# A change to a kernel

A Trainium2 kernel in raw Bass. Each change is traced through the code before it is run; then its result is given, and at the end why.

## The inputs

From the reference program:

~~~python
D_MODEL = 1024
BATCH = 1
SEQ = 256
DEPTH = 2
H_A = 8
DH_A = 128
D_CQ = 256
ROT_A = DH_A // 4
H_IDX = 8
D_IDX = 64
ROT_IDX = D_IDX // 4
TOPK_MAX = 256
Q_BLOCK = 128
ROPE_THETA = 500000.0
MAX_POS_OFFSET = 1024
N_R = 64
H_R = D_MODEL // N_R
D_R = H_R * N_R
LORA_W = 64
LORA_A = 64
LORA_V = 32
LORA_G = 128
GN_EPS = 64e-5
D_FF = ((8 * D_MODEL // 3 + 127) // 128) * 128
CONV_W = 3
LN_EPS = 1e-5
ATT_SIZES = (D_CQ, DH_A, DH_A, D_IDX, H_IDX)
RWKV_SIZES = (D_R, D_R, D_R, LORA_W, LORA_A, LORA_G)
N_ATT = sum(ATT_SIZES)
N_GATE = 2 * D_MODEL
N_RWKV = sum(RWKV_SIZES)
N_IN0 = N_ATT + N_GATE + N_RWKV
N_IN = N_IN0 + LORA_V
kernel_name = 'hybrid_dsa_rwkv7_deepnorm_trunk'
~~~

The reference program's inputs, by name, type and shape:

~~~text
x: float32 [1, 256, 1024]
positions: int32 [1, 256]
w_in0: float32 [1024, 5960]
w_in_rest: float32 [1, 1024, 5992]
b_gate: float32 [2, 2048]
g_cq: float32 [2, 256]
w_uq: float32 [2, 256, 1024]
w_iq: float32 [2, 256, 512]
g_ik: float32 [2, 64]
b_ik: float32 [2, 64]
w_oa: float32 [2, 1024, 1024]
mu_rwkv: float32 [2, 3328]
mu_vres: float32 [1, 32]
w0: float32 [2, 1024]
w2: float32 [2, 64, 1024]
a0: float32 [2, 1024]
a2: float32 [2, 64, 1024]
v0: float32 [1, 1024]
v2: float32 [1, 32, 1024]
g2: float32 [2, 128, 1024]
k_k: float32 [2, 1024]
k_a: float32 [2, 1024]
r_k: float32 [2, 16, 64]
g_lnx: float32 [2, 1024]
b_lnx: float32 [2, 1024]
w_ob: float32 [2, 1024, 1024]
w_out: float32 [2, 1024, 1024]
ln1_g: float32 [2, 1024]
ln1_b: float32 [2, 1024]
w_up: float32 [2, 1024, 5632]
conv_w: float32 [2, 3, 2816]
conv_b: float32 [2, 2816]
w_down: float32 [2, 2816, 1024]
ln2_g: float32 [2, 1024]
ln2_b: float32 [2, 1024]
~~~

## The kernel

This version passes the check below. Parts that the changes do not touch are left out, as marked.

~~~python
import math
from contextlib import ExitStack
import numpy as np
import concourse.bass as bass
from concourse import mybir
F32 = mybir.dt.float32
F32R = mybir.dt.float32r
I32 = mybir.dt.int32
U32 = mybir.dt.uint32
ALU = mybir.AluOpType
ACT = mybir.ActivationFunctionType
AX = mybir.AxisListType.X
P = 128
D = 1024
T = 256
DEPTH = 2
# ... lines 17 to 35 left out
CH = 64
NCH = T // CH
GROUPS = 4
GB = KB // GROUPS
NU = GB * NCH
NEG = -1e30
TAKEN = -3e38
# ... lines 43 to 55 stand in the diff
    return [-GAPS] * FIRST_MIDS + [GAPS * g + gap_of(g, i) for g in range(GROUPS)
                                   for i in range(1, 4 * len(round_pairs(g)), 2)]
def round_pairs(g):
    if g + 1 == GROUPS:
        return gates_of(g) + [("oa", i) for i in range(OA_EARLY)]
    return [("rkv", 3 * (g + 1) + t) for t in RKV_ORDER] + gates_of(g)
def gates_of(g):
    start = GATES_FIRST + sum(GATES_CHUNKS[:g])
    return [("gate", i) for i in range(start, start + GATES_CHUNKS[g])]
def pairs_done(g, lev=None, c=None):
# ... lines 66 to 85 left out
def scores_order(layer):
    k0, k1, v0, v1 = rkv_slots(0)[2:]
    fill = [("vres", 0)] * (layer > 0) + [k0, k1, v0]
# ... lines 89 to 115 left out
LEVELS = 6
BLOCKED = 3
HB = CH // 2
class Steps:
    def __init__(self, sem, names):
        self.sem, self.names, self.value, self.next = sem, names, {}, 0
        for r, steps in enumerate(names):
            for name in steps:
                self.value[r, name] = len(self.value) + 1
    def __call__(self, r, name):
        return self.sem, self.value[r, name]
    def inc(self, r, name):
        self.next += 1
        assert self.value[r, name] == self.next, (r, name, self.value[r, name], self.next)
        return self.sem, 1
def trunk(nc, x_in, pos_in, stream, lora_in, cpar_in, rpar_in, const_in, masks_in, out, x_dram, v_dram):
    ctx = ExitStack()
    with ctx:
        def sb(name, shape, dt=F32):
            return ctx.enter_context(nc.sbuf_tensor(name, shape, dt))
# ... lines 136 to 141 left out
        def sem(name):
            return ctx.enter_context(nc.semaphore(name))
        ps = ctx.enter_context(nc.psum_tensor("ps", [P, 8, 512], F32))
        def bank(n):
            return ps[:, n, :]
        def units(n):
# ... lines 148 to 153 stand in the diff
        def step64(n):
            return ps[:, n, 0:GB * CH].rearrange("p (b s) -> p b s", s=CH)
        def tok(n):
            return ps[:, n, :].rearrange("p (b t) -> p b t", t=T)
# ... lines 158 to 184 left out
        lg = scratch[:, 0:768]
# ... lines 186 to 195 left out
        tha, kkn = tha_kkn[:, 0, :, :], tha_kkn[:, 1, :, :]
        dA, dB, tmp = sb("dA", [P, GB, T]), sb("dB", [P, GB, T]), sb("tmp", [P, GB, T])
# ... lines 198 to 207 left out
        ak, rk = ak_rk[:, :, 0, :], ak_rk[:, :, 1, :]
        W, bt = W_bt[:, 0, :, :], W_bt[:, 1, :, :]
        kt, Vc = kt_V[:, 0, :, :], kt_V[:, 1, :, :]
        X, Y = X_Y[:, 0, :, :], X_Y[:, 1, :, :]
# ... lines 212 to 214 left out
        akV = sq
        Zs, Qs, S = sb("Zs", [P, GB, CH]), sb("Qs", [P, GB, CH]), sb("S", [P, 2, GB, CH])
        Sa = sb("Sa", [P, GB, CH])
        diag = [t[:, :, :].rearrange("p a b -> p (a b)") for t in (Zs, Qs)]
        ktV = sb("ktV", [P, (NCH - 1) * GB, CH])
        pend = sb("pend", [P, 2, GB, NCH])
        yt = sb("yt", [P, NU, CH])
# ... lines 222 to 268 left out
        def q64(h):
            return slice(64 * h, 64 * h + 64)
        def block_rows(h, i):
            return slice(64 * h + HB * i, 64 * h + HB * i + HB)
        def block_cols(i):
            return slice(HB * i, HB * i + HB)
        HEADS = (q64(0), q64(1))
        OTHER = (q64(1), q64(0))
        R = DEPTH * GROUPS
# ... lines 278 to 324 left out
        dve_dense = Steps(sem("dve_dense"), [sum([[n] if n[0] in shifted + ("oa", "ob") else
# ... lines 326 to 329 left out
        def by_layer(name, steps):
            return Steps(sem(name), [steps] * DEPTH)
        def by_round(name, steps):
            return Steps(sem(name), [steps] * R)
# ... lines 334 to 355 left out
        dve_x = Steps(sem("dve_x"), [[f"mix{i}" for i in range(4)] + [w + n for w in "AB" for n in norm_steps(l, w)]
# ... lines 357 to 359 left out
        act_lora = Steps(sem("act_lora"), [[f"w{i}" for i in lora_blocks(l)] + ["tanh"] + [f"x{i}" for i in lora_blocks(l)]
                                           for l in L2])
        dve_lora = Steps(sem("dve_lora"), [["w0", "x0", "x1", "w1"] + ["w2", "x2"] * (l > 0) for l in L2])
# ... lines 363 to 365 left out
        act_att = Steps(sem("act_att"), [["p", "ssq", "cqT", "kT", "qi", "qiT"]
# ... lines 367 to 371 left out
        dve_att = Steps(sem("dve_att"), [["wi", "kst", "kmv"] + rope("rk") + ["cq", "kic", "ki"] + rope("rki") + rope("rqi")
# ... lines 373 to 375 left out
                                         + sum([[f"causal{t}"] + sum([[f"max{t}{i}", f"rep{t}{i}"] for i in range(8)], [])
                                                + [f"sel{t}", f"selb{t}", f"keep{t}"] for t in range(TT)], [])
                                         + sum([[f"lh{g}", f"lg{g}", f"mx{g}", f"rc{g}", f"pn{g}"] for g in range(GROUPS)], [])
                                         for l in L2])
        pool_att = by_layer("pool_att", ["eps", "rs"])
        pe_prep = Steps(sem("pe_prep"), [(["ss", "zw", "za"] if r % GROUPS else ["zw", "za", "ss"]) + (["zv"] if r >= GROUPS else []) + ["rnT", "rnx"]
                                         for r in range(R)])
        act_prep = Steps(sem("act_prep"), [["kk2", "thw", "tha", "P", "Pp", "iP", "kt"]
                                           + (["thv"] if r >= GROUPS else []) for r in range(R)])
        dve_prep = Steps(sem("dve_prep"), [(["ss"] if r % GROUPS else []) + ["s", "cum", "cp"]
                                           + (["rnT", "pend"] if r % GROUPS else ["pend", "ss", "rnT"]) + [ "kkn", "k2", "kb", "arc", "bneg", "kp"]
# ... lines 387 to 404 stand in the diff
                           + sum([[f"Z{c}", f"T{c}"][0:2 if c < NCH - 1 else 1] * (c > 0) + [f"S{c}a", f"S{c}"] * (c < NCH - 1)
                                  for c in range(NCH)], []))
        dve_y = by_round("dve_y", ["y", "m", "m2", "yc", "v8", "yr", "yb1", "yb"])
        pool_y = by_round("pool_y", ["rstd"])
        block = ctx.enter_context(nc.Block())
        @block.sync
        def _(sp):
# ... lines 412 to 421 left out
            def refill(n, k, wait, value):
                sp.wait_ge(wait, value)
                src = stream[n] if isinstance(n, int) else stream[bass.ds(n, 1)].rearrange("a p d -> p (a d)")
                sp.dma_start(ring[:, k, :], src).then_inc(landed[k], 16)
# ... lines 426 to 438 left out
            while n < len(SLOTS):
# ... lines 440 to 445 left out
                wait = dve_split.sem if split else slot_used
# ... lines 447 to 462 left out
        def _(pool):
            def small_rows(l):
                if l:
                    pool.wait_ge(*pe_bonus(GROUPS * l - 1, "zg"))
                    pool.wait_ge(*pe_prep(GROUPS * l - 1, "za"))
# ... lines 468 to 519 left out
        def _(pe):
# ... lines 521 to 577 left out
            def turned_half(l, w, t):
# ... lines 579 to 585 left out
                for i in range(4):
                    for b in range(2):
                        dst = tok(banks[i])[:, b, t * P:t * P + P]
                        src = x_tok[:, t, (2 * i + b) * P:(2 * i + b + 1) * P]
                        if w == "T" and l == 0:
                            mm = pe.transpose(dst, src, ident)
                        else:
                            mm = pe.matmul(dst, src, diag[t], start=True, stop=True)
                    if w == "T":
                        mm.then_inc(*pe_x.inc(l, f"T{t}{i}"))
                    elif t:
                        mm.then_inc(*pe_x.inc(l, f"U{i}"))
            def prep_1(r):
                l, g = divmod(r, GROUPS)
                if g == 0:
                    pe.wait_ge(*dve_lora(l, "w0"))
                    pe.wait_ge(*dve_lora(l, "x0"))
                    pe.wait_ge(*act_att(l, "qT"))
                else:
                    pe.wait_ge(*act_att(l, f"o{g - 1}"))
                for b in range(GB):
# ... lines 607 to 622 stand in the diff
                    mm.then_inc(*pe_prep.inc(r, "zv"))
            def prep_ss(r):
                l, g = divmod(r, GROUPS)
# ... lines 626 to 632 stand in the diff
                        j = 2 * (TT * b + t)
                        mm = pe.matmul(bank(4)[:, j:j + 2], tmp[:, b, t * P:t * P + P], C["hsel"], start=True, stop=True)
                mm.then_inc(*pe_prep.inc(r, "ss"))
            def prep_rnT(r):
                pe.wait_ge(*pool_prep(r, "rn"))
                pe.transpose(bank(4)[0:8, 128:256], rn[:, :], ident).then_inc(*pe_prep.inc(r, "rnT"))
            def prep_rnx(r):
                pe.wait_ge(*dve_prep(r, "rnT"))
                for b in range(GB):
                    for t in range(TT):
                        j = TT * b + t
                        mm = pe.matmul(tok(4)[:, b, t * P:t * P + P], C["rowsel"][0:8, j * P:j * P + P], rnT[:, :],
                                       start=True, stop=True)
# ... lines 646 to 662 stand in the diff
                    mm = product(tok(7)[:, b, :], (lw_hi[1][:, c], lw_lo[:, 1, c]), (lx_hi[:, 1, :], lx_lo[:, 1, :]), True, True)
                mm.then_inc(*pe_bonus.inc(r, "zg"))
            def att_logits(l, g):
                r = GROUPS * l + g
                pe.wait_ge(*act_wkv(r, "tokB"))
# ... lines 668 to 671 left out
                mm.then_inc(*pe_att.inc(l, f"lg{g}"))
# ... lines 673 to 682 left out
            def att_values(l, g):
                pe.wait_ge(*act_att(l, f"pT{g}"))
# ... lines 685 to 695 left out
            def crossed(dst, left, right, u, start=True, stop=True):
                for q, o in zip(HEADS, OTHER):
                    mm = pe.matmul(dst[o], left[q, u, :], right[q], start=start, stop=stop)
                return mm
            def per_block(dst, left, right, u, right_of=block_cols):
                for i in range(2):
                    for h in range(2):
                        q = block_rows(h, i)
                        mm = pe.matmul(dst[q, 0:HB], left[q, u, block_cols(i)], right[q, u, right_of(i)], start=True, stop=True)
                return mm
            def across(dst, left, right, u, i, left_cols, right_cols):
                for h in range(2):
# ... lines 708 to 713 stand in the diff
                return mm
            def turned_unit(dst, src, u, to=HEADS):
                for q, o in zip(HEADS, to):
                    mm = pe.matmul(dst[o, u, :], src[q, u, :], ident[q, q], start=True, stop=True)
                return mm
            def turned(dst, src, to=HEADS):
                for u in range(NU):
                    mm = turned_unit(dst, src, u, to)
                return mm
            def wkv(r, fill):
                l, g = divmod(r, GROUPS)
                bc = lambda c: [NCH * b + c for b in range(GB)]
                fill(0)
                pe.wait_ge(*dve_prep(r, "bneg"))
# ... lines 728 to 734 stand in the diff
                pe.wait_ge(*dve_prep(r, "kp"))
                if g:
                    pe.wait_ge(*dve_y(r - 1, "y"))
                for u in range(NU):
                    gram_b = per_head(units(2)[:, u, :], b_of, rhs[:, u, :], u)
                    if u == NU - 1:
                        gram_b.then_inc(*pe_wkv.inc(r, "gramB"))
                    for q, o in zip(HEADS, OTHER):
                        gram_k = pe.matmul(units(4)[o, u, :], k_of[q, u, :], rhs[q, u, :], start=True, stop=True)
                gram_k.then_inc(*pe_wkv.inc(r, "gramK"))
                pe.wait_ge(*(dve_prep(r, "v") if l else dve_dense(l, ("rkv", 3 * g + 2))))
                for u in range(NU):
                    tok_v = turned_unit(unit64(6), by_unit(vs_own), u, OTHER)
                    if u == NU - 1:
                        tok_v.then_inc(*pe_wkv.inc(r, "V"))
                    tok_b = turned_unit(unit64(7), b_of, u)
                tok_b.then_inc(*pe_wkv.inc(r, "tokB"))
                for n in (1, 2, 3):
                    fill(n)
                pe.wait_ge(*dve_wkv(r, "nTrb"))
                for k in range(2):
                    for u in range(4 * k, 4 * k + 4):
                        w = per_head(half64("W", k)[:, u - 4 * k, :], nT, X[:, u, :], u)
                        if u == 4 * k + 3:
                            w.then_inc(*pe_wkv.inc(r, f"W1{k}"))
                        if u == 0:
                            pe.wait_ge(*dve_wkv(r, "akrk"))
                        side = turned_unit(unit64(5), k_of, u, OTHER)
                    if k == 0:
                        fill(4)
                side.then_inc(*pe_wkv.inc(r, "tokK"))
                pe.wait_ge(*act_wkv(r, "tokB"))
                for k in range(2):
                    pe.wait_ge(*act_wkv(r, f"W1{k}"))
                    for u in range(4 * k, 4 * k + 4):
                        xw = per_head(half64("XW", k)[:, u - 4 * k, :], Y, W[:, u, :], u)
                        if u == 4 * k + 3:
                            xw.then_inc(*pe_wkv.inc(r, f"XW1{k}"))
                        side = swapped(unit64(4)[:, u, :], ak[:, u, :], Vc[:, u, :])
                    if k == 0:
                        fill(5)
                side.then_inc(*pe_wkv.inc(r, "akV"))
                step_units = sum([bc(c) for c in range(NCH - 1)], [])
# ... lines 778 to 783 stand in the diff
                                w = per_head(dst, nT, X[:, u, :], u)
                            elif lev < LEVELS - 1:
                                w = per_block(dst, nT, X, u)
                            else:
# ... lines 788 to 801 stand in the diff
                        for u in range(4 * k, 4 * k + 4):
# ... lines 803 to 825 stand in the diff
                    s_old = S[:, (c + 1) % 2, :, :]
                    y = [unit64(5)[:, u, :] for u in bc(c)]
                    if c:
                        for b, u in enumerate(bc(c)):
                            mm = per_head(step64(2)[:, b, :], a_of, s_old[:, b, :], u)
                            if b == GB - 1:
                                mm.then_inc(*pe_wkv.inc(r, f"Z{c}"))
# ... lines 833 to 839 stand in the diff
                    if g + 1 < GROUPS and c == 0:
                        prep_v(r + 1)
                        prep_rnT(r + 1)
                    pe.wait_ge(*act_wkv(r, f"Q{c}"))
                    for b, u in enumerate(bc(c)):
                        if c < NCH - 1:
                            mm = per_head(step64(2)[:, b, :], bt, Qs[:, b, :], u)
                            if b == GB - 1:
                                mm.then_inc(*pe_wkv.inc(r, f"S{c}"))
                        mm = crossed(y[b], rb, Qs[:, b, :], u, start=(c == 0), stop=(c == 0 or b == GB - 1))
                    mm.then_inc(*pe_wkv.inc(r, f"y{c}"))
# ... lines 851 to 853 left out
            for l in L2:
# ... lines 855 to 911 left out
                def queries(j):
                    w = slot(l, "uq", j)
                    if j:
                        pe.wait_ge(*act_att(l, "kT"))
# ... lines 916 to 926 left out
                def scores_of(i):
                    pe.wait_ge(*act_att(l, "qiT" if i < 2 else f"s{i - 2}"))
# ... lines 929 to 959 left out
                r0 = GROUPS * l
                first = sum([pair_pieces(l, ("gate", i), xT) for i in range(GATES_FIRST)], [])
                for k, ps_ in enumerate(([], [prep_1], [prep_ss, prep_v], [prep_rnT], [prep_rnx])):
                    for p in ps_:
                        p(r0)
# ... lines 965 to 967 left out
                    piece()
                for g in range(GROUPS):
                    gaps = {n: [] for n in range(GAPS)}
# ... lines 971 to 979 stand in the diff
                    gaps[VALUES].append(lambda: att_values(l, g))
                    def fill(n):
                        for p in gaps[n]:
                            p()
                    wkv(r0 + g, fill)
# ... lines 985 to 987 left out
                y_back(r0 + GROUPS - 1)
# ... lines 989 to 1028 left out
        def _(act):
            def shift_scaled(l, n, dst, blocks):
                act.wait_ge(*pair_done(l, n))
                src = tok(pair_at[l, n] % 2)
# ... lines 1033 to 1053 left out
            def gate(l, i):
                act.wait_ge(*pair_done(l, ("gate", i)))
                src = tok(pair_at[l, ("gate", i)] % 2)
# ... lines 1057 to 1060 left out
            def xT_out(l):
                banks = x_banks(l, "T")
                for t in range(TT):
                    for i in (0, 2) if t else range(4):
                        act.wait_ge(*pe_x(l, f"T{t}{i}"))
                        dst, src = xT[:, 2 * i:2 * i + 2, t * P:t * P + P], tok(banks[i])[:, :, t * P:t * P + P]
# ... lines 1067 to 1090 left out
            def prep_kk(r):
                l, g = divmod(r, GROUPS)
                act.wait_ge(*dve_dense(l, ("rkv", 3 * g + 1)))
                if r:
                    act.wait_ge(*pe_bonus(r - 1, "bonus"))
                for b in range(GB):
                    last = act.activation(tmp[:, b, :], ks[:, b, :], ACT.Square, scale=cp(l, "k_k", GB * g + b))
                last.then_inc(*act_prep.inc(r, "kk2"))
            def prep_tanh(r, what, bias, dst, src):
                g = r % GROUPS
                act.wait_ge(*pe_prep(r, {"thw": "zw", "tha": "za", "thv": "zv"}[what]))
                for b in range(GB):
                    last = act.activation(dst[:, b, :], tok(src)[:, b, :], ACT.Tanh, scale=0.5, bias=dp(bias, GB * g + b))
                last.then_inc(*act_prep.inc(r, what))
            def prep_exp(r):
                g = r % GROUPS
                act.wait_ge(*dve_prep(r, "cp"))
                act.activation(flat(dA), flat(dB), ACT.Exp, scale=-DECAY).then_inc(*act_prep.inc(r, "P"))
                act.activation(flat(dC), flat(dC), ACT.Exp, scale=-DECAY).then_inc(*act_prep.inc(r, "Pp"))
                act.activation(flat(dB), flat(dB), ACT.Exp, scale=DECAY).then_inc(*act_prep.inc(r, "iP"))
                act.wait_ge(*pe_prep(r, "ss"))
                act.wait_ge(*act_prep(r, "tha"))
# ... lines 1113 to 1115 left out
                last.then_inc(*act_prep.inc(r, "kt"))
            def y_square(r):
                act.wait_ge(zeroed, 3)
                act.wait_ge(*dve_y(r, "yc"))
                act.activation(sq[:, :, :], yt[:, :, :], ACT.Square, scale=N_R ** -0.5, bias=half[:, 8:9]).then_inc(*act_y.inc(r, "sq"))
            def y_norm(r):
                l, g = divmod(r, GROUPS)
                act.wait_ge(*pe_yT(r, "yT"))
# ... lines 1124 to 1127 left out
                last.then_inc(*act_y.inc(r, "yn"))
            def att_exp(l, g):
# ... lines 1130 to 1134 left out
                last.then_inc(*act_att.inc(l, f"e{g}"))
            def att_pT(l, g):
                act.wait_ge(*pe_att(l, f"pT{g}"))
                act.copy(pT, ps[:, 6:8, 0:384]).then_inc(*act_att.inc(l, f"pT{g}"))
            def att_o(l, g):
                act.wait_ge(*pe_att(l, f"o{g}"))
                act.copy(oT[:, 2 * g:2 * g + 2, :], tok(6)).then_inc(*act_att.inc(l, f"o{g}"))
            def levels(r, lev):
                for k in range(2):
                    act.wait_ge(*pe_wkv(r, f"W{lev}{k}"))
                    n = CH if lev < BLOCKED else HB
                    act.copy(W[:, 4 * k:4 * k + 4, 0:n], half64("W", k)[:, :, 0:n]).then_inc(*act_wkv.inc(r, f"W{lev}{k}"))
                    if lev > 1:
                        mids_up_to(r // GROUPS, mids_by(GAPS * (r % GROUPS) + 1 + 2 * lev + k))
                if lev == 1:
                    act.wait_ge(*pe_wkv(r, "tokK"))
                    act.copy(kt, unit64(5)).then_inc(*act_wkv.inc(r, "tokK"))
                    if r % GROUPS:
                        y_square(r - 1)
                    mids_up_to(r // GROUPS, mids_by(GAPS * (r % GROUPS) + 4))
                    act.wait_ge(*pe_wkv(r, "akV"))
                    if r % GROUPS:
# ... lines 1157 to 1169 stand in the diff
                    act.wait_ge(v_saved, 16 * GROUPS)
                    act.dma_start(flat(vf), v_dram[0]).then_inc(v_back, 16)
                xT_out(l)
# ... lines 1173 to 1180 left out
                act.copy(xr_hi, flat(xT)).then_inc(*act_parts.inc(l, "xr"))
# ... lines 1182 to 1185 left out
                act.copy(p_tok[:, :, 512:N_ATT], bank(4)[:, 0:T].rearrange("p (t n) -> p t n", t=TT)[:, :, 0:N_ATT - 512]
                         ).then_inc(*act_att.inc(l, "p"))
                act.wait_ge(*act_att(l, "p"))
# ... lines 1189 to 1191 left out
                last.then_inc(*act_att.inc(l, "ssq"))
# ... lines 1193 to 1196 left out
                for i in lora_blocks(l):
# ... lines 1198 to 1200 left out
                    act.copy(lw_hi[i][0:n, :], lora_w[0:n, i, :]).then_inc(*act_lora.inc(l, f"w{i}"))
# ... lines 1202 to 1208 left out
                last.then_inc(*act_att.inc(l, "cqT"))
# ... lines 1210 to 1213 left out
                act.copy(kiT[q64(1), 1, :], bank(7)[q64(1), T:2 * T]).then_inc(*act_att.inc(l, "kT"))
                act.wait_ge(*act_lora(l, "tanh"))
                act.copy(lx_hi[:, 0, :], lora[:, 0, :]).then_inc(*act_lora.inc(l, "x0"))
# ... lines 1217 to 1219 left out
                act.copy(lx_hi[:, 1, :], lora[:, 1, :]).then_inc(*act_lora.inc(l, "x1"))
                def index_queries():
# ... lines 1222 to 1224 left out
                    last.then_inc(*act_att.inc(l, "qi"))
                def queries(j):
# ... lines 1227 to 1229 left out
                    last.then_inc(*act_att.inc(l, f"q{j}"))
                def index_turned():
# ... lines 1232 to 1234 left out
                    last.then_inc(*act_att.inc(l, "qiT"))
                def scores_of(i):
# ... lines 1237 to 1239 left out
                    act.activation(rel[:, i % 2, :], bank(2 + i % 2), ACT.Relu).then_inc(*act_att.inc(l, f"s{i}"))
                if l:
# ... lines 1242 to 1246 left out
                    act.copy(lx_hi[0:LORA_V, 2, :], lora[0:LORA_V, 2, :]).then_inc(*act_lora.inc(l, "x2"))
# ... lines 1248 to 1272 left out
                rkv(l, 0, 2)
                act.wait_ge(*pe_att(l, "qT"))
                for i in range(4):
# ... lines 1276 to 1283 stand in the diff
                    prep_tanh(r0, "thv", "hv0", thv, 6)
                for i in range(1, GATES_FIRST):
                    gate(l, i)
                    if i == 1:
                        mids_up_to(l, FIRST_MIDS + 1)
                for g in range(GROUPS):
                    r = r0 + g
                    nxt = g + 1 < GROUPS
                    if r:
                        act.wait_ge(*pe_wkv(r - 1, f"y{NCH - 1}"))
                    act.copy(Y, stack.unsqueeze(1).broadcast_to([P, NU, CH])).then_inc(*act_wkv.inc(r, "resetY"))
# ... lines 1295 to 1300 left out
                    act.wait_ge(*pe_wkv(r, "V"))
                    act.copy(Vc, unit64(6)).then_inc(*act_wkv.inc(r, "Vc"))
                    act.wait_ge(*pe_wkv(r, "tokB"))
                    act.copy(bt, unit64(7)).then_inc(*act_wkv.inc(r, "tokB"))
                    mids_up_to(l, mids_by(GAPS * g + 1))
                    for lev in range(LEVELS):
# ... lines 1307 to 1309 left out
                            att_exp(l, g)
                        if lev == 3:
                            act.wait_ge(*pe_bonus(r, "zg"))
# ... lines 1313 to 1322 stand in the diff
                            else:
                                gate(l, i)
                        if lev == 4:
# ... lines 1326 to 1328 left out
                        if not nxt and lev == 4:
                            act.copy(o_hi[0], blocks(oT, 0, 4)).then_inc(*act_parts.inc(l, "o0"))
                    att_o(l, g)
                    if not nxt:
# ... lines 1333 to 1340 stand in the diff
                            if kind == "gate":
                                gate(l, i)
                            elif kind == "rkv":
                                rkv(l, g + 1, i % 3)
# ... lines 1345 to 1349 left out
                        if c == 1 and nxt and l:
                            prep_tanh(r + 1, "thv", "hv0", thv, 6)
# ... lines 1352 to 1356 left out
                def yb_high(j):
                    act.wait_ge(*dve_y(r0 + GROUPS - 2 + j, "yb"))
# ... lines 1359 to 1377 left out
                for i in range(FB):
# ... lines 1379 to 1390 left out
                    act.copy(hid_hi[i], th).then_inc(*act_dense.inc(l, (n, "hi")))
# ... lines 1392 to 1396 left out
        def _(dve):
            def shift_add(l, n, dst, blocks):
                dve.wait_ge(*act_dense(l, n))
                src = tok(pair_at[l, n] % 2)
# ... lines 1401 to 1503 left out
            def update(r, dst, name, which, lev, k):
                out, mask, src = dst[:, 4 * k:4 * k + 4, :], mask_of(which, lev, 4), half64("XW", k)
                if lev == LEVELS - 1:
                    out, mask, src = out[:, :, HB:CH], mask[:, :, HB:CH], src[:, :, 0:HB]
                elif lev >= BLOCKED:
                    out, mask = [t.rearrange("p u (i s) -> p u i s", i=2) for t in (out, mask)]
                    src = src[:, :, 0:HB].unsqueeze(2).broadcast_to([P, 4, 2, HB])
# ... lines 1511 to 1584 left out
            def bonus(r):
                dve.wait_ge(*pe_bonus(r, "bonus"))
                dve.tensor_tensor(flat(bv), bank(6), flat(vs_own), ALU.mult).then_inc(*dve_bv.inc(r, "bv"))
# ... lines 1588 to 1704 left out
            def x_columns(l):
                for i in (1, 3):
                    dve.wait_ge(*pe_x(l, f"T1{i}"))
                    dst, src = xT[:, 2 * i:2 * i + 2, P:T], tok(x_banks(l, "T")[i])[:, :, P:T]
# ... lines 1709 to 1740 left out
            for l in L2:
                r0 = GROUPS * l
# ... lines 1743 to 1825 left out
                def scores_of(i):
# ... lines 1827 to 1829 left out
                    for j, h in enumerate(heads):
                        wi = p_tok[:, t, C_IW + h:C_IW + h + 1]
                        src = rel[:, i % 2, j * n:j * n + n]
# ... lines 1833 to 2011 left out
                for i in range(FB):
                    n = ("up", i)
                    c, th = conv[i % 2][:, 0, :], conv[i % 2][:, 1, :]
                    src = tok(pair_at[l, n] % 2)
# ... lines 2016 to 2059 left out
    for lev in range(LEVELS):
# ... lines 2061 to 2066 left out
def kernel(**inputs):
# ... lines 2068 to 2101 left out
    for name, v in arrays.items():
        arrays[name] = v = np.ascontiguousarray(v)
        args.append(nc.dram_tensor(name, v.shape, mybir.dt.from_np(v.dtype), kind="ExternalInput").ap())
    args.append(nc.dram_tensor("out_dram", (T, D), F32, kind="ExternalOutput").ap())
    args.append(nc.dram_tensor("x_saved_dram", (T, D), F32, kind="Internal").ap())
    args.append(nc.dram_tensor("v_saved_dram", (GROUPS, P, GB * T), F32, kind="Internal").ap())
# ... lines 2108 to 2110 left out
~~~

## The check

Each version is built for the chip and then run in the instruction-level simulator with its race detector on. The run must end, and the outputs must be finite and agree with the reference within bounds. A version can fail by a data race, a semaphore race, a deadlock, NaN or inf, wrong values, a read of memory that it has not written, or a refusal by the build. The simulator fills memory that was never written with NaN and refuses most reads of bytes that still belong to an earlier tile.

## Change 1, to the kernel above

~~~diff
--- before.py
+++ after.py
@@ -43,13 +43,14 @@
 RING = 4
 GATES_FIRST = 3
 GATES_CHUNKS = [1,1,1,2]
-LEVEL_GAPS = [[1, 5, 6, 7, 9, 10]] + [[0, 1, 5, 6, 9, 10]] * (GROUPS - 1)
+LEVEL_GAPS = [[1, 5, 6, 7, 9, 10]] + [[0, 1, 5, 6, 8, 10]] * (GROUPS - 1)
 CHUNK_GAPS = [[14, 15, 17, 18, 19, 20, 21, 22, 23, 24]] * (GROUPS - 1) + [[14, 15, 16, 17, 18, 19, 20, 21, 22, 23]]
 OA_EARLY = 2
 RKV_ORDER = (1, 0, 2)
 FIRST_MIDS = 2 + 3 * GB
 GAPS = 14 + 3 * NCH
-LOGITS, Y_BACK, BONUS, PROBS, SQUARES, VALUES = 3, 7, 8, 11, 12, 13
+LOGITS, PROBS, SQUARES, VALUES = 3, 11, 12, 13
+OUT_GATE, BONUS = [8] + [7] * (GROUPS - 1), [8] + [9] * (GROUPS - 1)
 def gap_of(g, piece):
     return (LEVEL_GAPS[g] + CHUNK_GAPS[g])[piece]
 def mid_gaps():
@@ -148,6 +149,8 @@
             return ps[:, n:n + 2, :].rearrange("p k (u s) -> p (k u) s", s=P)
         def unit64(n):
             return ps[:, n, :].rearrange("p (u s) -> p u s", s=CH)
+        def rkv64(c):
+            return ps[:, 7, c * GB * CH:(c + 1) * GB * CH].rearrange("p (b s) -> p b s", s=CH)
         def half64(what, k):
             a = 4 * CH * ("W", "XW").index(what)
             return ps[:, 2 + k, a:a + 4 * CH].rearrange("p (u s) -> p u s", s=CH)
@@ -387,18 +390,18 @@
                                            + (["v1", "v2", "v"] if r >= GROUPS else []) + ["rkk"] for r in range(R)])
         pool_prep = by_round("pool_prep", ["rn"])
         pe_wkv = by_round("pe_wkv", ["gramB", "gramK", "V", "tokB"]
-                          + sum([[f"W{l}0", f"W{l}1"] + {1: ["tokK"], 2: ["rkV"]}.get(l, [])
-                                 + (["XW10", "XW11", "akV"] if l == 1 else ["XW20", "ktV", "XW21"] if l == 2 else
+                          + sum([[f"W{l}0"] + ["ktV"] * (l == 2) + [f"W{l}1"] + {1: ["tokK"]}.get(l, [])
+                                 + (["XW10", "XW11", "akV"] if l == 1 else
                                     [f"XW{l}{k}" if l < LEVELS - 1 else f"WtY{l}{k}" for k in range(2)]) for l in lv], [])
                           + sum([[f"Z{c}"] * (c > 0) + [f"Q{c}"] + ([f"S{c}"] if c < NCH - 1 else []) + [f"y{c}"]
                                  for c in range(NCH)], []))
-        pe_bonus = by_round("pe_bonus", ["bonus", "zg"])
+        pe_bonus = Steps(sem("pe_bonus"), [["zg", "bonus"] if r % GROUPS else ["bonus", "zg"] for r in range(R)])
         act_g = by_round("act_g", ["g"])
         dve_bv = by_round("dve_bv", ["bv"])
         pe_yT = by_round("pe_yT", ["yT"])
-        act_wkv = by_round("act_wkv", ["resetY", "Vc", "tokB"] + sum([[f"W{l}0", f"W{l}1"] + ["tokK", "akV"] * (l == 1) + ["ktV"] * (l == 2) + ["rkV"] * (l == 3)
+        act_wkv = by_round("act_wkv", ["resetY", "Vc", "tokB"] + sum([[f"W{l}0", f"W{l}1"] + ["tokK", "akV"] * (l == 1) + ["ktV"] * (l == 2)
                                                                            for l in lv], [])
-                           + [f"Q{c}" for c in range(NCH)])
+                           + [f"Q{c}" for c in range(NCH - 1)] + ["rkV_first", f"Q{NCH - 1}", "rkV"])
         act_y = by_round("act_y", ["sq", "yn"])
         dve_wkv = by_round("dve_wkv", ["Y0", "X0", "nTrb", "akrk"]
                            + sum([([f"X{l}{k}"] if l < LEVELS - 1 else []) + [f"Y{l}{k}"] for l in lv for k in range(2)], [])
@@ -607,16 +610,16 @@
                     c = slice((GB * g + b) * P, (GB * g + b) * P + P)
                     for n, (w, x) in enumerate(((lw_hi[0][:, c], lx_hi[:, 0, :]), (lw_hi[0][:, c], lx_lo[:, 0, :]),
                                                 (lw_lo[:, 0, c], lx_hi[:, 0, :]))):
-                        zw = pe.matmul(tok(6)[:, b, :], w[q64(0)], x[q64(0)], start=(n == 0), stop=(n == 2))
+                        zw = pe.matmul(tok(7)[:, b, :], w[q64(0)], x[q64(0)], start=(n == 0), stop=(n == 2))
                         if b == GB - 1 and n == 2:
                             zw.then_inc(*pe_prep.inc(r, "zw"))
-                        za = pe.matmul(tok(7)[:, b, :], w[q64(1)], x[q64(1)], start=(n == 0), stop=(n == 2))
+                        za = pe.matmul(tok(6)[:, b, :], w[q64(1)], x[q64(1)], start=(n == 0), stop=(n == 2))
                 za.then_inc(*pe_prep.inc(r, "za"))
             def prep_v(r):
                 l, g = divmod(r, GROUPS)
                 if l:
                     pe.wait_ge(*dve_lora(l, "x2"))
-                    pe.wait_ge(*act_prep(r, "thw"))
+                    pe.wait_ge(*act_prep(r, "tha"))
                     for b in range(GB):
                         c = (GB * g + b) * P
                         mm = pe.matmul(tok(6)[:, b, :], lw_hi[2][0:96, c:c + P], lx_hi[0:96, 2, :], start=True, stop=True)
@@ -626,7 +629,7 @@
                 if g == 0:
                     pe.wait_ge(*act_att(l, "qT"))
                 else:
-                    pe.wait_ge(*act_wkv(r - 1, "ktV"))
+                    pe.wait_ge(*act_wkv(r - 1, "akV"))
                 pe.wait_ge(*act_prep(r, "kk2"))
                 for b in range(GB):
                     for t in range(TT):
@@ -646,17 +649,17 @@
                 mm.then_inc(*pe_prep.inc(r, "rnx"))
             def y_back(r):
                 pe.wait_ge(*dve_y(r, "yr"))
-                if (r + 1) % GROUPS:
-                    pe.wait_ge(*dve_att(r // GROUPS, f"lh{(r + 1) % GROUPS}"))
-                else:
-                    pe.wait_ge(*act_att(r // GROUPS, f"o{GROUPS - 1}"))
+                pe.wait_ge(*act_att(r // GROUPS, f"o{GROUPS - 1}"))
                 mm = turned(unit64(6), yt, OTHER)
                 mm.then_inc(*pe_yT.inc(r, "yT"))
             def bonus(r):
                 l, g = divmod(r, GROUPS)
                 pe.wait_ge(*dve_prep(r, "rkk"))
-                pe.wait_ge(*(act_y(r - 1, "yn") if g else dve_att(l, f"lg{g}")))
+                pe.wait_ge(*(act_y(r - 1, "yn") if g else dve_att(l, f"lh{g}")))
                 pe.matmul(bank(6), C["bones"], flat(tmp), start=True, stop=True).then_inc(*pe_bonus.inc(r, "bonus"))
+            def out_gate(r):
+                l, g = divmod(r, GROUPS)
+                pe.wait_ge(*dve_att(l, f"lg{g}"))
                 pe.wait_ge(*dve_lora(l, "w1"))
                 for b in range(GB):
                     c = slice((GB * g + b) * P, (GB * g + b) * P + P)
@@ -708,6 +711,8 @@
                     q, o = block_rows(h, i), block_rows(h, 1 - i)
                     mm = pe.matmul(dst[o, 0:HB], left[q, u, left_cols], right[q, u, right_cols], start=True, stop=True)
                 return mm
+            def joined(u):
+                return across(half64("XW", u // 4)[:, u % 4, :], W, Y, u, 1, block_cols(0), block_cols(1))
             def swapped(dst, left, right):
                 for q, o in zip(HEADS, OTHER):
                     mm = pe.matmul(dst[q], left[o], right[o], start=True, stop=True)
@@ -728,7 +733,7 @@
                 if g == 0:
                     pe.wait_ge(*act_att(l, "s5"))
                 else:
-                    pe.wait_ge(*act_wkv(r - 1, f"Q{NCH - 1}"))
+                    pe.wait_ge(*act_wkv(r - 1, "rkV"))
                 arc = arcs[r % 2]
                 a_of, r_of = arc[:, :, 0, :], arc[:, :, 1, :]
                 rhs = arc[:, :, :, :].rearrange("p u a s -> p u (a s)")
@@ -778,6 +783,9 @@
                 for lev in range(2, LEVELS):
                     for k in range(2):
                         pe.wait_ge(*dve_wkv(r, f"X{lev - 1}{k}"))
+                        if lev == LEVELS - 1 and k == 1:
+                            pe.wait_ge(*act_wkv(r, f"W{lev}0"))
+                            pe.wait_ge(*dve_wkv(r, f"Y{lev - 1}0"))
                         for u in range(4 * k, 4 * k + 4):
                             dst = half64("W", k)[:, u - 4 * k, :]
                             if lev < BLOCKED:
@@ -788,14 +796,26 @@
                                 w = across(dst, nT, X, u, 0, block_cols(1), block_cols(0))
                             if u == 4 * k + 3:
                                 w.then_inc(*pe_wkv.inc(r, f"W{lev}{k}"))
-                            if lev == 2:
+                            if lev == LEVELS - 1 and k == 1:
+                                wty = joined(u - 4)
+                            if lev == 2 and u < len(step_units):
                                 if u == 0:
                                     pe.wait_ge(*act_wkv(r, "tokK"))
-                                side = swapped(unit64(5)[:, u, :], rk[:, u, :], Vc[:, u, :])
-                        if lev == 2 and k == 1:
-                            side.then_inc(*pe_wkv.inc(r, "rkV"))
+                                v = step_units[u]
+                                side = swapped(unit64(5)[:, u, :], kt[:, v, :], Vc[:, v, :])
+                                if u == len(step_units) - 1:
+                                    side.then_inc(*pe_wkv.inc(r, "ktV"))
                         if k == 0:
                             fill(2 + 2 * lev)
+                    if lev == LEVELS - 1:
+                        wty.then_inc(*pe_wkv.inc(r, f"WtY{lev}0"))
+                        fill(3 + 2 * lev)
+                        pe.wait_ge(*act_wkv(r, f"W{lev}1"))
+                        pe.wait_ge(*dve_wkv(r, f"Y{lev - 1}1"))
+                        for u in range(4, NU):
+                            wty = joined(u)
+                        wty.then_inc(*pe_wkv.inc(r, f"WtY{lev}1"))
+                        continue
                     for k in range(2):
                         pe.wait_ge(*act_wkv(r, f"W{lev}{k}"))
                         pe.wait_ge(*dve_wkv(r, f"Y{lev - 1}{k}"))
@@ -803,23 +823,21 @@
                             dst = half64("XW", k)[:, u - 4 * k, :]
                             if lev < BLOCKED:
                                 mm = per_head(dst, Y, W[:, u, :], u)
-                            elif lev < LEVELS - 1:
+                            else:
                                 mm = per_block(dst, Y, W, u, lambda i: block_cols(0))
-                            else:
-                                mm = across(dst, W, Y, u, 1, block_cols(0), block_cols(1))
-                            if lev == 2 and u < len(step_units):
+                            if lev == 2 and g:
                                 if u == 0:
-                                    pe.wait_ge(*act_wkv(r, "akV"))
-                                v = step_units[u]
-                                side = swapped(unit64(4)[:, u, :], kt[:, v, :], Vc[:, v, :])
-                                if u == len(step_units) - 1:
-                                    side.then_inc(*pe_wkv.inc(r, "ktV"))
-                        mm.then_inc(*pe_wkv.inc(r, f"XW{lev}{k}" if lev < LEVELS - 1 else f"WtY{lev}{k}"))
+                                    pe.wait_ge(*dve_y(r - 1, "yr"))
+                                    pe.wait_ge(*dve_att(l, f"lh{g}"))
+                                side = turned_unit(unit64(6), yt, u, OTHER)
+                                if u == NU - 1:
+                                    side.then_inc(*pe_yT.inc(r - 1, "yT"))
+                        mm.then_inc(*pe_wkv.inc(r, f"XW{lev}{k}"))
                         if k == 0:
                             fill(3 + 2 * lev)
                 if g + 1 < GROUPS:
                     prep_1(r + 1)
-                pe.wait_ge(*act_wkv(r, "rkV"))
+                pe.wait_ge(*act_wkv(r, "ktV"))
                 for c in range(NCH):
                     if c:
                         pe.wait_ge(*dve_wkv(r, f"S{c - 1}"))
@@ -833,7 +851,12 @@
                             crossed(y[b], r_of, s_old[:, b, :], u, start=(b == 0), stop=False)
                     fill(14 + 3 * c)
                     pe.wait_ge(*dve_wkv(r, f"Z{c}" if c else f"Y{LEVELS - 1}1"))
+                    if c == 0 and g + 1 < GROUPS:
+                        pe.wait_ge(*act_prep(r + 1, "thw"))
+                    if c == NCH - 1:
+                        pe.wait_ge(*act_wkv(r, "rkV_first"))
                     for b, u in enumerate(bc(c)):
+                        swapped(rkv64(c)[:, b, :], rk[:, u, :], Vc[:, u, :])
                         mm = per_head(step64(3)[:, b, :], Y, Zs[:, b, :] if c else akV[:, u, :], u)
                     mm.then_inc(*pe_wkv.inc(r, f"Q{c}"))
                     fill(15 + 3 * c)
@@ -971,9 +994,8 @@
                     for n, p in enumerate(sum([pair_pieces(l, p, xT) for p in round_pairs(g)], [])):
                         gaps[gap_of(g, n)].append(p)
                     gaps[LOGITS].append(lambda: att_logits(l, g))
-                    if g:
-                        gaps[Y_BACK].append(lambda: y_back(r0 + g - 1))
-                    gaps[BONUS].append(lambda: bonus(r0 + g))
+                    gaps[BONUS[g]].append(lambda: bonus(r0 + g))
+                    gaps[OUT_GATE[g]].append(lambda: out_gate(r0 + g))
                     gaps[PROBS].append(lambda: att_probs(l, g))
                     if g + 1 < GROUPS:
                         gaps[SQUARES].append(lambda: prep_ss(r0 + g + 1))
@@ -1157,13 +1179,20 @@
                         act.wait_ge(*dve_y(r - 1, "v8"))
                     act.copy(akV[:, :, :], unit64(4)).then_inc(*act_wkv.inc(r, "akV"))
                 if lev == 2:
+                    act.copy(ktV[:, :, :], unit64(5)[:, 0:(NCH - 1) * GB, :]).then_inc(*act_wkv.inc(r, "ktV"))
                     if r % GROUPS:
                         y_norm(r - 1)
-                    act.wait_ge(*pe_wkv(r, "ktV"))
-                    act.copy(ktV[:, :, :], unit64(4)[:, 0:(NCH - 1) * GB, :]).then_inc(*act_wkv.inc(r, "ktV"))
             def chunk(r, c):
                 act.wait_ge(*pe_wkv(r, f"Q{c}"))
                 act.copy(Qs[:, :, :], step64(3)).then_inc(*act_wkv.inc(r, f"Q{c}"))
+                steps = {NCH - 2: range(NCH - 1), NCH - 1: [NCH - 1]}.get(c, [])
+                if len(steps):
+                    n, a = len(steps), steps[0] * GB * CH
+                    src = ps[:, 7, a:a + n * GB * CH].rearrange("p (c b s) -> p c b s", b=GB, s=CH)
+                    dst = yt[:, :, :].rearrange("p (b c) s -> p c b s", b=GB)[:, steps[0]:steps[0] + n]
+                    for q, o in zip(HEADS, OTHER):
+                        last = act.copy(dst[o], src[q])
+                    last.then_inc(*act_wkv.inc(r, "rkV" if c == NCH - 1 else "rkV_first"))
             for l in L2:
                 r0 = GROUPS * l
                 if l:
@@ -1276,8 +1305,8 @@
                     last = act.copy(qT[:, 2 * i:2 * i + 2, :], tok(4 + i))
                 last.then_inc(*act_att.inc(l, "qT"))
                 prep_kk(r0)
-                prep_tanh(r0, "thw", "hw0", dA, 6)
-                prep_tanh(r0, "tha", "ha0", tha, 7)
+                prep_tanh(r0, "thw", "hw0", dA, 7)
+                prep_tanh(r0, "tha", "ha0", tha, 6)
                 prep_exp(r0)
                 gate(l, 0)
                 if l:
@@ -1313,10 +1342,6 @@
                             if g:
                                 act.wait_ge(*dve_y(r - 1, "yb"))
                             act.copy(gT[:, :, :], tok(7)).then_inc(*act_g.inc(r, "g"))
-                            act.wait_ge(*pe_wkv(r, "rkV"))
-                            for q, o in zip(HEADS, OTHER):
-                                last = act.copy(yt[o, :, :], unit64(5)[q])
-                            last.then_inc(*act_wkv.inc(r, "rkV"))
                         for kind, i in pairs_done(g, lev=lev - 1):
                             if kind == "rkv":
                                 rkv(l, g + 1, i % 3)
@@ -1333,8 +1358,8 @@
                         act.wait_ge(*act_att(l, f"o{g}"))
                         act.copy(o_hi[1], blocks(oT, 4, 4)).then_inc(*act_parts.inc(l, "o1"))
                     if nxt:
-                        prep_tanh(r + 1, "thw", "hw0", dA, 6)
-                        prep_tanh(r + 1, "tha", "ha0", tha, 7)
+                        prep_tanh(r + 1, "thw", "hw0", dA, 7)
+                        prep_tanh(r + 1, "tha", "ha0", tha, 6)
                     for c in range(NCH):
                         mids_up_to(l, mids_by(GAPS * g + 13 + 3 * c))
                         for kind, i in pairs_done(g, c=c - 1):
~~~

### Trace

1. Hunks in order.
- Constants: a level piece moves from gap 9 to 8 for g>0. Y_BACK goes. OUT_GATE is [8,7,7,7] and BONUS is [8,9,9,9].
- `rkv64(c)`: bank 7, columns 128c to 128c+127.
- Steps: `ktV` sits between W20 and W21. PE's `rkV` is gone. ACT gets `rkV_first` and a late `rkV`. pe_bonus order depends on g.
- prep_1: zw in bank 7, za in bank 6; prep_v waits for `tha`.
- prep_ss waits for `akV` (bank 4).
- y_back, bonus and out_gate are split, with lh/lg waits.
- `joined` is added; the first PE wait of a round becomes `rkV`.
- Levels: ktV moves to bank 5. Level 5 interleaves W51 with the first join. yT is issued inside XW20/XW21.
- Chunks: rk·V goes to bank 7 before each Q.
- ACT: ktV copy without its own wait; rk·V copies to yt inside `chunk`; tanh sources swapped; the old rkV copy is removed.

2. Counts for pe_wkv. GB=2, NCH=4, NU=8, and step_units has 6 entries. In level 2, k=0 issues u=0..3 and W20 increments at u=3. With k=1, `side` at u=5 increments ktV, and W21 follows at u=7. The list is W20, ktV, W21, XW20, XW21, so the asserts hold. At u=6,7 no side is issued. Level 5 increments W50, then W51 on `w` at u=7, then WtY50 on `joined(3)`, issued after that w, then WtY51. This matches the list.

3. Can ACT read bank 5 before ktV is complete? It copies after `act.wait_ge(*pe_wkv(r, f"W{lev}{k}"))` for W21. That value is above ktV, and the Trainium skill on TensorE says MATMULs complete in program order. Closed. PE writes bank 5 only after `pe.wait_ge(*act_wkv(r, "tokK"))`, which covers both the old bank contents and the kt operand. Later y writes into bank 5 wait for `act_wkv(r, "ktV")`, which also implies akV for Q0's operand.

4. Level 5 banks. half64("W",0) and half64("XW",0) share bank 2; k=1 uses bank 3. Joined(0..3) writes bank 2 while W51 writes bank 3. Are bank 2 readers finished? ACT's W50 copy is waited for, and so is Y40. X40's update precedes Y40 in dve_wkv. The second joins wait for W51 and Y41. Could ACT fail to reach W50? Its copy waits only for W50, which PE has issued before the new wait. The mids after that copy stand between it and W51, but W50 is already signalled. No cycle.
`fill(12)` runs after k=0 and `fill(13)` after WtY50, so no gap is lost through `continue`.

5. ACT order of act_wkv at the tail: chunk 0 Q0, chunk 1 Q1, chunk 2 Q2 then rkV_first, chunk 3 Q3 then rkV. The list agrees. Layout for c=2: n=3, a=0, source (c b s) with 3·2·64=384 columns. For c=3, a=384, n=1. Destination unit is b·4+c, the same as `bc(c)`. `swapped` writes dst[q], and the copy goes to yt[o], as the removed copy did. The operands are legal: ACT reads PSUM and writes SBUF.

6. Bank 7 around the chunks. Before c=0, zw is there; its reader is ACT's `thw`. PE waits `act_prep(r + 1, "thw")`. ACT issues that tanh before chunk 0 and it needs only zw, issued by prep_1 before the chunks, so there is no cycle. In the last group the earlier content is pT, whose reader att_pT signals before att_values at gap 13. PE writes c=0,1,2 before ACT reads at Q2. The write for c=3 would collide with that read, since bank and quadrants are equal; `pe.wait_ge(*act_wkv(r, "rkV_first"))` closes it. ACT reaches rkV_first without Q3. The read after Q3 is followed in the next round by the wait for `rkV`.

7. Do rk and Vc live long enough? They are now read during the chunks. ACT rewrites Vc after the next V; the next gramK, whose result feeds akrk, is also later on PE. Completion in order covers those printed rewrites. Any alias of ak_rk or kt_V in the omitted declarations is not visible.

8. Bank 6 and prep. `za` moves to bank 6, so prep_v must follow tha; it now does. prep_1 for g>0 waits for o{g-1}, which is ACT's last read of bank 6. For the opening round qT covers banks 4 to 7. The tanh sources are 7 for thw and 6 for tha at both call sites. prep_ss: bank 4 now has akV as its last ACT reader, and the new wait names it.

9. Bonus and gate. For g=0 gap 8 appends bonus and then out_gate; for g>0 zg comes at 7 and bonus at 9. The Steps lists match. zg in bank 7 waits for lg. Bonus in bank 6 waits for yn, or for lh when g=0. The earlier y_back wrote bank 6 under lh alone, so lh is consistent with bank 6. ACT's zg wait at level 3 is met by gap 7, or by gap 8, which PE issues before W31. prep_kk's wait for bonus is now the larger count of that round. small_rows waits for zg, now the smaller one; bonus reads `bones` and tmp, not lora rows.

10. Could the inlined yT deadlock? PE waits for `dve_y(r - 1, "yr")` and lh{g} before XW20's first side, formerly at gap 7 after XW20. If DVE placed yr behind its XW20 update, a cycle would arise. The printed constraints are that ACT's akV copy waits for v8, ACT copies W20 only afterwards, and XW20 needs W20. Thus v8 already precedes XW20, and yr is the next dve_y step. The Vector order between v8 and yr against update X20 is left out. Similarly lg must come before XW21 is needed, and DVE's bv after X21; those lines are also left out.
ACT's own order is sound: the ktV copy precedes y_norm, y_norm waits for yT, and PE issues yT without needing W30.

11. Who orders ACT's late yt write with DVE's `y`? The old PE waited for rkV before the chunks, so a DVE wait for y3 alone would have sufficed. Now y3 follows Q3 but not rkV. If DVE waits for `act_wkv(r,"rkV")` itself, the new count carries over; that line is left out. On the other side, yt's previous data: ACT passed y_norm(r-1), which waited for yT, before chunk 2, and gT's copy waited for yb. The overwrite is safe.

12. Layer end: y_back for g=3 waits for yr and o3 and writes bank 6 with yt. The `y` chain precedes it. Bank 7's next user after the last chunk is in omitted code, with yr standing in front of y_back.

13. Weighing: the printed lines form no failure. The riskiest new access is the bank 7 write of rkv64(3) beside ACT's read, closed by the rkV_first wait. Dependencies remain in omitted Vector lines, among them the place of yr before XW20 and the wait for rkV in front of y. A race would be the likelier failure of the two, but neither is shown. The forecast is a pass, with moderate confidence.

Verdict before the run: it passes the check (chance of passing: 66 in 100).

### Result

The version passed the check. It also gave the right result on a Trainium2 chip.

## Why change 1 passed

A near version failed with a data race:

~~~text
PsumBankConflict: PSUM bank conflict (core 0): PE WRITE(ps) and the earlier Activation READ(ps) both use PSUM bank 2, partitions 0-31, and nothing orders them: the earlier instruction is Activation instruction #126 and engine PE is only synchronized with Activation instructions through #125.
Prior Instruction I-11734 : ACT TensorCopy out=[dt.float32@yt_set+32768:[[512, 64], [64, 3], [256, 2], [1, 64]]] in=[dt.float32@ps_set+1152:[[4096, 64], [1, 384]]] 
[cut]
~~~

From that version to this one (the hunks that bear on the fault; 3 others are left out):

~~~diff
--- before.py
+++ after.py
@@ -151,6 +151,5 @@
             return ps[:, n, :].rearrange("p (u s) -> p u s", s=CH)
         def rkv64(c):
-            a = (c + 1) % NCH * GB * CH
-            return ps[:, 2, a:a + GB * CH].rearrange("p (b s) -> p b s", s=CH)
+            return ps[:, 7, c * GB * CH:(c + 1) * GB * CH].rearrange("p (b s) -> p b s", s=CH)
         def half64(what, k):
             a = 4 * CH * ("W", "XW").index(what)
@@ -403,5 +402,5 @@
         act_wkv = by_round("act_wkv", ["resetY", "Vc", "tokB"] + sum([[f"W{l}0", f"W{l}1"] + ["tokK", "akV"] * (l == 1) + ["ktV"] * (l == 2)
                                                                            for l in lv], [])
-                           + [f"Q{c}" for c in range(NCH)] + ["rkV"])
+                           + [f"Q{c}" for c in range(NCH - 1)] + ["rkV_first", f"Q{NCH - 1}", "rkV"])
         act_y = by_round("act_y", ["sq", "yn"])
         dve_wkv = by_round("dve_wkv", ["Y0", "X0", "nTrb", "akrk"]
@@ -612,8 +611,8 @@
                     for n, (w, x) in enumerate(((lw_hi[0][:, c], lx_hi[:, 0, :]), (lw_hi[0][:, c], lx_lo[:, 0, :]),
                                                 (lw_lo[:, 0, c], lx_hi[:, 0, :]))):
-                        zw = pe.matmul(tok(6)[:, b, :], w[q64(0)], x[q64(0)], start=(n == 0), stop=(n == 2))
+                        zw = pe.matmul(tok(7)[:, b, :], w[q64(0)], x[q64(0)], start=(n == 0), stop=(n == 2))
                         if b == GB - 1 and n == 2:
                             zw.then_inc(*pe_prep.inc(r, "zw"))
-                        za = pe.matmul(tok(7)[:, b, :], w[q64(1)], x[q64(1)], start=(n == 0), stop=(n == 2))
+                        za = pe.matmul(tok(6)[:, b, :], w[q64(1)], x[q64(1)], start=(n == 0), stop=(n == 2))
                 za.then_inc(*pe_prep.inc(r, "za"))
             def prep_v(r):
@@ -853,4 +852,8 @@
                     fill(14 + 3 * c)
                     pe.wait_ge(*dve_wkv(r, f"Z{c}" if c else f"Y{LEVELS - 1}1"))
+                    if c == 0 and g + 1 < GROUPS:
+                        pe.wait_ge(*act_prep(r + 1, "thw"))
+                    if c == NCH - 1:
+                        pe.wait_ge(*act_wkv(r, "rkV_first"))
                     for b, u in enumerate(bc(c)):
                         swapped(rkv64(c)[:, b, :], rk[:, u, :], Vc[:, u, :])
@@ -1185,11 +1188,10 @@
                 steps = {NCH - 2: range(NCH - 1), NCH - 1: [NCH - 1]}.get(c, [])
                 if len(steps):
-                    n, a = len(steps), (steps[0] + 1) % NCH * GB * CH
-                    src = ps[:, 2, a:a + n * GB * CH].rearrange("p (c b s) -> p c b s", b=GB, s=CH)
+                    n, a = len(steps), steps[0] * GB * CH
+                    src = ps[:, 7, a:a + n * GB * CH].rearrange("p (c b s) -> p c b s", b=GB, s=CH)
                     dst = yt[:, :, :].rearrange("p (b c) s -> p c b s", b=GB)[:, steps[0]:steps[0] + n]
                     for q, o in zip(HEADS, OTHER):
                         last = act.copy(dst[o], src[q])
-                    if c == NCH - 1:
-                        last.then_inc(*act_wkv.inc(r, "rkV"))
+                    last.then_inc(*act_wkv.inc(r, "rkV" if c == NCH - 1 else "rkV_first"))
             for l in L2:
                 r0 = GROUPS * l
~~~

The weak spot is the Activation read of three rk·V blocks after Q2, which runs while PE goes on. PE waits only for the Q2 copy before the next step's matmuls, and the yt copies come after that copy.

In the near version `rkv64` lay in bank 2. The message's source offset 1152 is 2·512+128, and its 384 columns are c=0,1,2. PE was ordered only through #125, likely the Q2 copy, and #126 is a yt copy. The PE write is likely the S2 matmul into `step64(2)`, issued straight after the Q2 wait; the message does not name it. The columns are disjoint (0–127 against 128–511), but the checker's rule is by bank and partitions, and the Trainium skill on PSUM states the same.

Here `ps[:, 7, c * GB * CH:(c + 1) * GB * CH]` moves the blocks out of the bank that Z and S write. The remaining PE write to bank 7 beside that read, rk·V for c=3, is held by `pe.wait_ge(*act_wkv(r, "rkV_first"))`. The `thw` wait frees bank 7 from zw before c=0. The near version on a chip: not run.

The trace in hindsight. The forecast was right. Step 6 decided it: it found the bank 7 read beside the c=3 write and closed it with `rkV_first`. It did not weigh bank 2, where `step64(2)` is written right after Q2.

Step 6 is false in one clause, "followed in the next round by the wait for `rkV`": that holds for g>0 only; at g=0 PE waits for `act_att(l, "s5")`, which stands later on the Activation queue. Step 1 makes the same slip where it says that the first PE wait of a round becomes `rkV`. Step 9 is too general where it says that the wait of `prep_kk` for bonus is now the larger count of that round: a round with g=0 keeps the order bonus, zg, so there bonus is still the smaller count. That did no harm, because the wait names the step it needs.

Steps 7, 10, 11 and 12 left aliases, the Vector order and the layer end to left-out lines. The pass settles for the simulator that yr and lg come without a cycle and that y is ordered after the late yt copies.

To carry over. When a PSUM result is parked for a later copy by another engine, list every PE write to that bank, in any columns, between the last semaphore PE waited for and the end of that copy. Each needs another bank or quadrant, or a wait that orders it with the copy, such as one on the copy itself or on a later compute instruction of the engine that copies.
